# A change to a kernel

A Trainium2 kernel in Tile for eight cores. Each change is traced through the code before it is run; then its result is given, and at the end why.

## The inputs

From the reference program:

~~~python
D_MODEL = 1024
BATCH = 1
SEQ = 1024
DEPTH = 1
HEAD_DIM = 64
N_HEADS_MIX = 8
BRANCH_WIDTH = N_HEADS_MIX * HEAD_DIM
N_BRANCHES = 3
IDX_HEADS = 16
IDX_DIM = 64
TOPK_MAX = 256
Q_BLOCK = 128
D_FF = 4 * D_MODEL
LN_EPS = 1e-5
DEEPNORM_ALPHA = (2.0 * DEPTH) ** 0.25
DEEPNORM_BETA = (8.0 * DEPTH) ** -0.25
FORGET_BIAS_MEAN = 3.0
IN_SIZES = (
    BRANCH_WIDTH, BRANCH_WIDTH, BRANCH_WIDTH,
    IDX_HEADS * IDX_DIM, IDX_DIM, IDX_HEADS,
    BRANCH_WIDTH, BRANCH_WIDTH, BRANCH_WIDTH,
    N_HEADS_MIX,
    BRANCH_WIDTH, BRANCH_WIDTH, BRANCH_WIDTH,
    N_BRANCHES * D_MODEL,
)
V_SECTIONS = (2, 8, 12)
IN_COLS = sum(IN_SIZES)
kernel_name = 'hybrid_dsa_fox_stickbreak_gated_deepnorm'
_drawn_inputs = setup_float32
def setup_float32(seed: int = 0) -> dict:
    key = jax.random.key(0)
    ks = jax.random.split(key, 12)
    x = jax.random.normal(ks[0], (BATCH, SEQ, D_MODEL), jnp.float32)
    sec_keys = jax.random.split(ks[1], len(IN_SIZES))
    secs = []
    for i, size in enumerate(IN_SIZES):
        sc = D_MODEL ** -0.5 * (DEEPNORM_BETA if i in V_SECTIONS else 1.0)
        secs.append(jax.random.normal(sec_keys[i], (DEPTH, D_MODEL, size), jnp.float32) * sc)
    w_in = jnp.concatenate(secs, axis=-1)
    b_forget = FORGET_BIAS_MEAN + 0.5 * jax.random.normal(ks[2], (DEPTH, N_HEADS_MIX), jnp.float32)
    w_branch = jax.random.normal(ks[3], (DEPTH, N_BRANCHES, BRANCH_WIDTH, D_MODEL), jnp.float32) * (BRANCH_WIDTH ** -0.5 * DEEPNORM_BETA)
    w_out = jax.random.normal(ks[4], (DEPTH, D_MODEL, D_MODEL), jnp.float32) * (D_MODEL ** -0.5 * DEEPNORM_BETA)
    ln1_g = 1.0 + 0.05 * jax.random.normal(ks[5], (DEPTH, D_MODEL), jnp.float32)
    ln1_b = 0.02 * jax.random.normal(ks[6], (DEPTH, D_MODEL), jnp.float32)
    w_ff1 = jax.random.normal(ks[7], (DEPTH, D_MODEL, D_FF), jnp.float32) * (D_MODEL ** -0.5 * DEEPNORM_BETA)
    w_ff2 = jax.random.normal(ks[8], (DEPTH, D_FF, D_MODEL), jnp.float32) * (D_FF ** -0.5 * DEEPNORM_BETA)
    ln2_g = 1.0 + 0.05 * jax.random.normal(ks[9], (DEPTH, D_MODEL), jnp.float32)
    ln2_b = 0.02 * jax.random.normal(ks[10], (DEPTH, D_MODEL), jnp.float32)
    return {'x': x, 'w_in': w_in, 'b_forget': b_forget, 'w_branch': w_branch, 'w_out': w_out,
            'ln1_g': ln1_g, 'ln1_b': ln1_b, 'w_ff1': w_ff1, 'w_ff2': w_ff2,
            'ln2_g': ln2_g, 'ln2_b': ln2_b}
def setup_float32(seed=0):
    import zlib
    import numpy as np
    out = dict(_drawn_inputs(seed))
    spreads = {}
    factors = {'b_forget': 64.0, 'ln1_b': 2.736, 'ln2_b': 2.924}
    for name, (base, spread) in spreads.items():
        noise = np.random.default_rng([zlib.crc32(name.encode()), seed]).standard_normal(out[name].shape)
        drawn = base * np.exp(spread * noise) if base else spread * noise
        out[name] = __import__('jax').numpy.asarray(drawn.astype(out[name].dtype))
    for name, factor in factors.items():
        out[name] = (out[name] * factor).astype(out[name].dtype)
    return out
def setup_inputs():
    return {k: jnp.asarray(v).astype(jnp.bfloat16) for k, v in setup_float32(0).items()}
~~~

## The kernel

This version passes the check below.

~~~python
import concourse.bass as bass
from concourse import mybir
from concourse.replica_groups import get_cc_xor_peer_info
BF = mybir.dt.bfloat16
F32 = mybir.dt.float32
ACT = mybir.ActivationFunctionType
ALU = mybir.AluOpType
AX = mybir.AxisListType
ET = mybir.EngineType
NEG = -1.0e30
ALPHA = 2.0 ** 0.25
EPS = 1e-5
SCALE = 0.5 / ALPHA
N_BIS = 13
GROUPS = [list(range(8))]
def input_shard_spec():
    return {}
def kernel(tc, ins, outs):
    nc = tc.nc
    out = outs[0]
    x = ins["x"][0]
    w_in = ins["w_in"][0]
    w_branch = ins["w_branch"][0]
    pid = nc.partition_id()
    SYNC = mybir.DependencyInfo(mybir.DependencyClass.Sync, mybir.DependencyReason.DATA)
    dsp = bass.ds
    def wait_for(later, earlier):
        tc.add_manual_dep(later.ins, earlier.ins.name, SYNC, reason="prefetch order")
    from contextlib import ExitStack
    with ExitStack() as ctx:
        sb = ctx.enter_context(tc.sbuf_pool(name="sb", bufs=1))
        ps = ctx.enter_context(tc.psum_pool(name="ps", bufs=1))
        nc.scalar.preload_act_table_set("softplus")
        ctx.enter_context(tc.manual_schedule(engines={ET.PE, ET.DVE, ET.Activation}))
        def T(name, shape, dt=BF, tag=None, bufs=1):
            return sb.tile(list(shape), dt, name=name, tag=tag or name, bufs=bufs)
        def big(name):
            return ps.tile([128, 1024], F32, name=name, tag="pbig", bufs=1)
        def sm(name, shape=(128, 512), dt=F32):
            return ps.tile(list(shape), dt, name=name, tag="psm", bufs=6)
        def kslice(w, lo, n):
            return w[:, lo : lo + n].rearrange("(t p) c -> p t c", p=128)
        def headcols(base, n=64):
            return w_in[:, dsp(pid * n + base, n)].rearrange("(t p) c -> p t c", p=128)
        def exchange(dst, src, stream, gather=False):
            with tc.collective(replica_groups=GROUPS, shared_outs=[dst], sems=1, stream=stream) as cc:
                (recv,) = cc.sems
                if gather:
                    inc = cc.remote_dma_broadcast_einops(dst, src, remote_sem=recv, repeat="R p f -> S p R f")
                else:
                    inc = cc.remote_dma_broadcast_einops(dst, src, remote_sem=recv, rearrange="R p S f -> S p R f")
                cc.wait_inc(recv, inc, acquire=[dst])
        def mm(out_, lhsT, rhs, start, stop):
            return nc.tensor.matmul(out_, lhsT=lhsT, rhs=rhs, start=start, stop=stop, skip_group_check=True)
        wsm = T("wsm", [128, 8, 1112], tag="S3")
        WKI, WQK, WV, WG = 0, 128, 512, 728
        wqi = T("wqi", [128, 8, 128], tag="S1")
        xs = T("xs", [128, 8, 1024], tag="S4")
        for lo, n in ((0, 2), (2, 2), (4, 2), (6, 2)):
            nc.sync.dma_start(out=xs[:, lo : lo + n],
                              in_=x[lo * 128 : (lo + n) * 128].rearrange("(a p) c -> p a c", p=128))
            if lo == 0:
                nc.sync.dma_start(out=wqi[:], in_=headcols(1536, 128))
        nc.sync.dma_start(out=wsm[:, :, WKI : WKI + 64], in_=kslice(w_in, 2560, 64))
        nc.sync.dma_start(out=wsm[:, :, WV + 192 : WV + 200], in_=kslice(w_in, 4176, 8))
        nc.sync.dma_start(out=wsm[:, :, WV + 200 : WV + 216], in_=kslice(w_in, 2624, 16))
        for j, base in enumerate((1024, 3664, 5208)):
            nc.sync.dma_start(out=wsm[:, :, WV + 64 * j : WV + 64 * j + 64], in_=headcols(base))
        xown = T("xown", [128, 1024])
        xloads = []
        xloads.append(nc.sync.dma_start(out=xown[:], in_=x[dsp(pid * 128, 128), :]))
        for j, base in ((4, 4184), (5, 4696), (0, 0), (1, 512), (2, 2640), (3, 3152)):
            xloads.append(nc.sync.dma_start(out=wsm[:, :, WQK + 64 * j : WQK + 64 * j + 64], in_=headcols(base)))
        for j in range(3):
            xloads.append(nc.sync.dma_start(out=wsm[:, :, WG + 128 * j : WG + 128 * j + 128], in_=headcols(5720 + 1024 * j, 128)))
        gbl = T("gbl", [128, 2, 8])
        for j, nm in enumerate(("ln1_g", "ln1_b")):
            xloads.append(nc.sync.dma_start(out=gbl[:, j], in_=ins[nm][0].rearrange("(t p) -> p t", p=128)))
        bfb = T("bfb", [128, 8])
        xloads.append(nc.sync.dma_start(out=bfb[:], in_=ins["b_forget"][0].partition_broadcast(128)))
        def select(t_, op, fill, base, pattern, mult):
            nc.gpsimd.affine_select(out=t_, in_=t_, compare_op=op, fill=fill, base=base, pattern=pattern,
                                    channel_multiplier=mult)
        wz = T("wz", [128, 512])
        nc.vector.memset(wz[:], 0.0)
        identf = T("identf", [128, 128], F32)
        nc.gpsimd.memset(identf[:], 1.0)
        select(identf[:], ALU.is_equal, 0.0, 0, [[-1, 128]], 1)
        ident_ = T("ident", [128, 128])
        ident = ident_[:]
        caus = T("caus", [128, 1920], tag="H4")
        nc.vector.memset(caus[:, 0:1024], 0.0)
        nc.vector.memset(caus[:, 1024:1920], NEG)
        caus_i = nc.gpsimd.affine_select(out=caus[:, 896:1024], in_=caus[:, 896:1024], compare_op=ALU.is_ge, fill=NEG,
                                         base=0, pattern=[[-1, 128]], channel_multiplier=1)
        QF, KF, QA, KA, QS, KS = [T(n, [128, 1024]) for n in ("QF", "KF", "QA", "KA", "QS", "KS")]
        for t_ in (QA, KA):
            nc.vector.memset(t_[64:128], 0.0)
        for t_ in (QS, KS):
            for n in range(2):
                nc.scalar.copy(out=t_[64:128, 512 * n : 512 * n + 512], in_=wz[64:128])
        vall = T("vall", [128, 2, 8, 65])
        nc.vector.memset(vall[:, 0, :, 64:65], 1.0)
        nc.vector.tensor_copy(out=ident, in_=identf[:])
        def warm(k):
            wu = sm("wu")
            for _ in range(k):
                nc.tensor.matmul(wu[:], lhsT=wz[:, 0:128], rhs=wz[:], start=True, stop=True)
        warm(9)
        powt = T("powt", [128, N_BIS + 1], F32)
        for j in range(N_BIS + 1):
            nc.gpsimd.memset(powt[:, j : j + 1], 2.0 ** -(j + 1))
        io8 = T("io8", [128, 8], F32)
        for j in range(8):
            nc.gpsimd.memset(io8[:, j : j + 1], float(j + 1))
        slt = T("slt", [2, 8], F32)
        for h in range(8):
            nc.gpsimd.memset(slt[:, h : h + 1], 2.0 ** -(h + 1))
        for t_ in (QF, KF):
            nc.gpsimd.memset(t_[64:128], 0.0)
        nc.gpsimd.memset(QF[64:80], 1.0)
        nc.gpsimd.memset(KF[96:112], 1.0)
        kq = T("kq", [2, 2, 1024], tag="S6")
        kpb = T("kpb", [1, 1024], tag="nmo")
        for dst, pattern in ((kq[0:1, 0], [[8, 128], [0, 8]]), (kpb[:], [[0, 128], [1, 8]])):
            wait_for(nc.gpsimd.iota(dst, pattern=pattern, base=0, channel_multiplier=0,
                                    allow_small_or_imprecise_dtypes=True), caus_i)
        wait_for(nc.gpsimd.tensor_copy(out=kq[0:2, 1], in_=slt[:, dsp(pid, 1)].to_broadcast([2, 1024])), caus_i)
        ngD = T("ngD", [128, 512])
        nc.gpsimd.tensor_copy(out=ngD[:], in_=caus[:, 512:1024])
        xT = T("xT", [128, 8, 8, 128], tag="S2")
        def x_T(t):
            pt = sm("pt", (128, 1024), BF)
            for d in range(8):
                nc.tensor.transpose(pt[:, d * 128 : d * 128 + 128], xs[:, t, d * 128 : d * 128 + 128], ident)
            ptv = pt[:].rearrange("p (d s) -> p d s", d=8)
            nc.vector.tensor_copy(out=xT[:, t, 0:5], in_=ptv[:, 0:5])
            nc.scalar.copy(out=xT[:, t, 5:8], in_=ptv[:, 5:8])
        qis = T("qis", [128, 8, 128], tag="C3")
        qiT = T("qiT", [128, 8, 128], tag="A2")
        def qi_quarter(n):
            pq = sm("pqi", (128, 256))
            for d in range(8):
                mm(pq[:], wqi[:, d], xT[:, 2 * n : 2 * n + 2, d], d == 0, d == 7)
            nc.scalar.copy(out=qis[:, 2 * n : 2 * n + 2].rearrange("p a b -> p (a b)"), in_=pq[:])
        kio = T("kio", [128, 128], tag="kio")
        kiT = T("kiT", [128, 8, 128], tag="KIT")
        x_T(0)
        warm(1)
        x_T(1)
        warm(1)
        qi_quarter(0)
        for t in range(2, 8):
            x_T(t)
            if t == 5:
                qi_quarter(1)
        nc.vector.tensor_copy(out=wsm[:, :, WKI + 64 : WKI + 128], in_=wsm[:, :, WKI : WKI + 64])
        xoT = T("xoT", [128, 8, 128], tag="B2")
        nc.vector.tensor_copy(out=xoT[:].unsqueeze(1), in_=xT[:, dsp(pid, 1)])
        qi_quarter(2)
        qi_quarter(3)
        exchange(qiT[:], qis[:], "idx")
        pk = sm("pki", (128, 128))
        for d in range(8):
            nc.tensor.matmul(pk[:], lhsT=wsm[:, d, WKI : WKI + 128], rhs=xoT[:, d], start=d == 0, stop=d == 7)
        nc.vector.tensor_copy(out=kio[:], in_=pk[:])
        exchange(kiT[:], kio[:], "ki", gather=True)
        pw = sm("pw", (128, 16))
        for d in range(8):
            nc.tensor.matmul(pw[:], lhsT=xoT[:, d], rhs=wsm[:, d, WV + 200 : WV + 216], start=d == 0, stop=d == 7)
        wi = T("wi", [128, 16], F32)
        nc.vector.tensor_copy(out=wi[:], in_=pw[:])
        dg = T("dg", [128, 16, 128], tag="E4")
        for h in [h for h in range(16) if h // 2 not in (3, 6)]:
            (nc.vector if h < 6 else nc.gpsimd).tensor_scalar(out=dg[:, h], in0=ident, scalar1=wi[:, h : h + 1],
                                                              scalar2=None, op0=ALU.mult)
        va = T("va", [128, 8, 64])
        vf, vs = [vall[:, j] for j in range(2)]
        fw = T("fw", [128, 8, 8], F32)
        VAall = T("VAall", [128, 8, 512], tag="S4")
        def v_proj(t2):
            pv = sm("pv", (128, 400))
            for i in range(2):
                t = 2 * t2 + i
                for d in range(8):
                    ticks.append(mm(pv[:, 200 * i : 200 * i + 200], xT[:, t, d],
                                    wsm[:, d, WV : WV + 200], d == 0, d == 7))
            pvv = pv[:].rearrange("p (i c) -> p i c", i=2)
            ts = slice(2 * t2, 2 * t2 + 2)
            nc.scalar.copy(out=fw[:, ts], in_=pvv[:, :, 192:200])
            nc.scalar.copy(out=va[:, ts], in_=pvv[:, :, 0:64])
            for b_ in range(2):
                nc.scalar.copy(out=vall[:, b_, ts, 0:64], in_=pvv[:, :, 64 + 64 * b_ : 128 + 64 * b_])
        ticks = []
        st = T("st", [128, 16], F32)
        psc = [sm("psc%d" % n) for n in range(2)]
        pairs = [(0, hp) for hp in range(8)] + [(1, hp) for hp in (0, 3, 1, 2, 6, 4, 5, 7)]
        pooled = (3, 6, 9, 12)
        done = [0, 0]
        pool_adds = []
        rls = {}
        extrema = []
        def dots(i):
            n, hp = pairs[i]
            if i % 6 < 4:
                rl = T("rl", [128, 2, 512], tag="rl", bufs=4)
            else:
                rl = T("rl", [128, 2, 512], tag=("gt", "W8")[i % 2])
            rls[i] = rl
            two = i % 3 != 2
            p = None if two else big("pd")
            pds = [sm("pd%d" % o) for o in range(2)] if two else [p[:, 0:512], p[:, 512:1024]]
            for o in range(2):
                ticks.append(mm(pds[o][:] if two else pds[o], qiT[64 * o : 64 * o + 64, hp],
                                kiT[64 * o : 64 * o + 64, 4 * n : 4 * n + 4].rearrange("p a b -> p (a b)"), True, True))
            if two:
                if i in pooled:
                    for o in range(2):
                        nc.vector.tensor_scalar(out=rl[:, o], in0=pds[o][:], scalar1=0.0,
                                                scalar2=wi[:, 2 * hp + o : 2 * hp + o + 1], op0=ALU.max, op1=ALU.mult)
                    pool_adds.append(nc.gpsimd.tensor_tensor(out=rl[:, 0], in0=rl[:, 0], in1=rl[:, 1], op=ALU.add))
                    if extrema:
                        extrema.pop(0)()
                else:
                    on_act = i - 1 in pooled
                    if on_act:
                        nc.scalar.activation(out=rl[:, 0], in_=pds[0][:], func=ACT.Relu)
                    else:
                        nc.vector.tensor_scalar(out=rl[:, 0], in0=pds[0][:], scalar1=0.0, scalar2=None, op0=ALU.max)
                        if extrema:
                            extrema.pop(0)()
                    nc.scalar.activation(out=rl[:, 1], in_=pds[1][:], func=ACT.Relu)
            else:
                nc.scalar.activation(out=rl[:].rearrange("p a b -> p (a b)"), in_=p[:], func=ACT.Relu)
        def acc(i):
            n, hp = pairs[i]
            done[n] += 1
            parts = [(ident, 0)] if i in pooled else [(dg[:, 2 * hp + o], o) for o in range(2)]
            for w_, o in parts:
                mm(psc[n][:], w_, rls[i][:, o], done[n] == 1 and o == 0, done[n] == 8 and w_ is parts[-1][0])
            if done[n] == 8:
                for col, op in ((12 + n, ALU.min), (2 + n, ALU.max)):
                    extrema.append(lambda col=col, op=op: nc.vector.tensor_reduce(
                        out=st[:, col : col + 1], in_=psc[n][:], axis=AX.X, op=op))
        v_proj(0)
        for i in range(3):
            dots(i)
            if i == 0:
                dots0 = ticks[-1]
                for ld in xloads:
                    wait_for(ld, dots0)
        v_proj(1)
        for k in range(0, 16, 3):
            early = 3
            for i in range(k + 3, min(k + 3 + early, 16)):
                dots(i)
            for i in sorted(range(k, min(k + early, 16)), key=lambda i: i in pooled):
                acc(i)
        for e_ in extrema:
            e_()
        class _Later:
            def __getattr__(self, nm):
                def call(*a_, **k_):
                    i = getattr(nc.gpsimd, nm)(*a_, **k_)
                    wait_for(i, pool_adds[-1])
                    return i
                return call
        gp = _Later()
        def gsel(t_, op, fill_, base, pattern, mult):
            gp.affine_select(out=t_, in_=t_, compare_op=op, fill=fill_, base=base, pattern=pattern,
                             channel_multiplier=mult)
        ngT = T("ngT", [128, 128])
        ngTs = T("ngTs", [128, 128])
        gp.memset(ngT[:], 0.0)
        gp.memset(ngTs[:], 0.0)
        gsel(ngT[:], ALU.is_ge, NEG, 0, [[1, 128]], -1)
        gsel(ngTs[:], ALU.is_gt, NEG, 0, [[1, 128]], -1)
        ntri = T("ntri", [128, 128])
        gp.memset(ntri[:], -1.0)
        gsel(ntri[:], ALU.is_ge, 0.0, 0, [[-1, 128]], 1)
        utri = T("utri", [128, 128], F32)
        gp.memset(utri[:], 1.0)
        gsel(utri[:], ALU.is_ge, 0.0, 0, [[1, 128]], -1)
        onesf = T("onesf", [128, 128], F32)
        gp.memset(onesf[:], 1.0)
        nupp = T("nupp", [128, 128])
        gp.memset(nupp[:], -1.0)
        gsel(nupp[:], ALU.is_gt, 0.0, 0, [[1, 128]], -1)
        mone = T("mone", [128, 1], F32)
        gp.memset(mone[:], -1.0)
        blk = T("blk", [16, 2, 8])
        gp.memset(blk[:], 1.0)
        gsel(blk[:], ALU.is_equal, 0.0, 0, [[-8, 2], [-1, 8]], 1)
        blk2 = T("blk2", [128, 8])
        for p0 in (64, 96):
            gp.tensor_tensor(out=blk2[p0 : p0 + 16], in0=blk[:, 0], in1=blk[:, 1], op=ALU.add)
        nc.sync.dma_start(out=KA[80:81, :], in_=kq[0:1, 0])
        nc.sync.dma_start(out=KA[81:82, :], in_=kpb[0:1])
        nc.sync.dma_start(out=QA[80:82, :], in_=kq[0:2, 1])
        mhalf = T("mhalf", [128, 1], F32)
        gp.memset(mhalf[:], -0.5)
        for t2 in range(2, 4):
            v_proj(t2)
        exchange(VAall[:], va[:].rearrange("p a b -> p (a b)"), "va", gather=True)
        def headqk(j, qt, kt_, ns_=(0, 1)):
            for n in ns_:
                ns = slice(n * 512, n * 512 + 512)
                p = sm("pqk")
                for d in range(8):
                    ticks.append(mm(p[:], wsm[:, d, WQK + 128 * j : WQK + 128 * j + 128], xT[:, 4 * n : 4 * n + 4, d], d == 0, d == 7))
                nc.scalar.activation(out=qt[0:64, ns], in_=p[0:64], func=ACT.Copy, scale=0.125)
                nc.scalar.copy(out=kt_[0:64, ns], in_=p[64:128])
        headqk(2, QS, KS)
        QAo = T("QAo", [128, 8, 128], tag="B2")
        KAall = T("KAall", [128, 8, 1024], tag="S1")
        fb = T("fb", [128, 8, 8], F32)
        nc.gpsimd.tensor_tensor(out=fb[:], in0=fw[:], in1=bfb[:].unsqueeze(1).to_broadcast([128, 8, 8]), op=ALU.add)
        headqk(0, QA, KA)
        exchange(KAall[:], KA[:], "ka", gather=True)
        exchange(QAo[:], QA[:].rearrange("p (a b) -> p a b", a=8), "qa")
        sp = T("sp", [128, 8], F32)
        nc.scalar.activation(out=sp[:], in_=fb[:, :, dsp(pid, 1)].rearrange("p t o -> p (t o)"), func=ACT.Softplus,
                             scale=-1.0)
        pre = T("pre", [128, 8], F32)
        nc.gpsimd.memset(pre[:, 0:1], 0.0)
        for t in range(1, 8):
            nc.gpsimd.tensor_tensor(out=pre[:, t : t + 1], in0=pre[:, t - 1 : t], in1=sp[:, t - 1 : t], op=ALU.add)
        def rows_split(src, eng, nm):
            hb = T("hb" + nm, [128, 8])
            h16 = T("h16" + nm, [128, 16], F32)
            eng.tensor_copy(out=hb[:], in_=src)
            eng.tensor_copy(out=h16[:, 0:8], in_=hb[:])
            eng.tensor_tensor(out=h16[:, 8:16], in0=src, in1=hb[:], op=ALU.subtract)
            return h16
        def rows_T(h16):
            pT = sm("pT", (16, 128))
            nc.tensor.transpose(pT[:], h16[:], identf[:])
            return pT
        def rows_put(pT, dst, p0):
            rw = T("rw%d" % p0, [128, 128])
            nc.scalar.copy(out=rw[p0 : p0 + 16], in_=pT[:])
            for a in (0, 4):
                nc.gpsimd.tensor_tensor(out=dst[p0 : p0 + 16, 128 * a : 128 * a + 512].rearrange("p (a b) -> p a b", a=4),
                                        in0=rw[p0 : p0 + 16].unsqueeze(1).to_broadcast([16, 4, 128]),
                                        in1=blk2[p0 : p0 + 16, a : a + 4].unsqueeze(2).to_broadcast([16, 4, 128]), op=ALU.mult)
        lps = T("lps", [128, 12, 512], tag="S8")
        def stick_z(pz, c, kt, q0, last):
            diag = kt >= 4 * c
            mm(pz[:, q0:512], KS[:, kt * 128 : kt * 128 + 128], QS[:, 512 * c + q0 : 512 * c + 512], True,
               last and not diag)
            if diag:
                mm(pz[:, q0 : q0 + 128], ident, ngTs[:], False, last)
        def stick_sp(c, kts):
            for kt in kts:
                q0 = max(0, kt - 4 * c) * 128
                pz = sm("pzs")
                mm(pz[:, q0:512], KS[:, kt * 128 : kt * 128 + 128], QS[:, 512 * c + q0 : 512 * c + 512], True, True)
                nc.scalar.activation(out=lps[:, 4 * c + kt, q0:512], in_=pz[:, q0:512], func=ACT.Softplus)
                if kt >= 4 * c:
                    blk_ = lps[:, 4 * c + kt, q0 : q0 + 128]
                    nc.gpsimd.affine_select(out=blk_, in_=blk_, compare_op=ALU.is_gt, fill=0.0, base=0,
                                            pattern=[[1, 128]], channel_multiplier=-1)
        stick_sp(0, (3, 2, 1, 0))
        headqk(1, QF, KF, (0,))
        stick_sp(1, (7, 6, 5, 4))
        headqk(1, QF, KF, (1,))
        pc = sm("pc", (128, 8))
        nc.tensor.matmul(pc[:], lhsT=utri[:], rhs=sp[:], start=True, stop=False)
        nc.tensor.matmul(pc[:], lhsT=onesf[:], rhs=pre[:], start=False, stop=True)
        negc = T("negc", [128, 8], F32)
        nc.scalar.copy(out=negc[:], in_=pc[:])
        h16c = rows_split(negc[:], nc.gpsimd, "c")
        stick_sp(1, (3, 2, 1, 0))
        sc = T("sc", [128, 1024], F32, tag="F4")
        junk = T("junk", [128, 1024], tag="rl", bufs=4)
        cnt = T("cnt", [128, N_BIS], F32)
        cl = T("cl", [128, N_BIS], F32)
        mid = T("mid", [128, N_BIS + 1], F32)
        steps = T("steps", [128, N_BIS + 1], F32)
        base = T("base", [128, N_BIS + 1], F32)
        dlt = T("dlt", [128, N_BIS + 1], F32)
        v8 = T("v8", [128, 8], F32)
        oh = T("oh", [128, 8], F32)
        nmo = T("nmo", [128, 1024], tag="nmo")
        V = nc.vector
        V.tensor_tensor(out=st[:, 0:1], in0=st[:, 12:13], in1=st[:, 13:14], op=ALU.min)
        V.tensor_tensor(out=st[:, 3:4], in0=st[:, 2:3], in1=st[:, 3:4], op=ALU.max)
        for n in range(2):
            V.scalar_tensor_tensor(out=sc[:, 512 * n : 512 * n + 512], in0=psc[n][:], scalar=st[:, 0:1],
                                   in1=caus[:, dsp(896 + 512 * n - pid * 128, 512)], op0=ALU.subtract, op1=ALU.add)
        V.tensor_tensor(out=st[:, 1:2], in0=st[:, 3:4], in1=st[:, 0:1], op=ALU.subtract)
        V.tensor_scalar(out=steps[:], in0=powt[:], scalar1=st[:, 1:2], scalar2=None, op0=ALU.mult)
        V.tensor_copy(out=mid[:, 0:1], in_=steps[:, 0:1])
        V.tensor_scalar(out=junk[:], in0=sc[:], scalar1=mid[:, 0:1], scalar2=None, op0=ALU.is_ge, op1=ALU.add,
                        accum_out=cnt[:, 0:1])
        nc.gpsimd.tensor_tensor(out=base[:, 0:1], in0=mid[:, 0:1], in1=steps[:, 1:2], op=ALU.subtract)
        for j in range(N_BIS):
            V.tensor_scalar(out=dlt[:, j : j + 1], in0=cnt[:, j : j + 1], scalar1=255.5, scalar2=steps[:, j : j + 1],
                            op0=ALU.is_ge, op1=ALU.mult)
            if j < N_BIS - 1:
                V.scalar_tensor_tensor(out=junk[:], in0=sc[:], scalar=dlt[:, j : j + 1],
                                       in1=base[:, j : j + 1].to_broadcast([128, 1024]), op0=ALU.subtract,
                                       op1=ALU.is_ge, accum_out=cnt[:, j + 1 : j + 2])
                nc.gpsimd.tensor_tensor(out=mid[:, j + 1 : j + 2], in0=base[:, j : j + 1], in1=dlt[:, j : j + 1], op=ALU.add)
                nc.gpsimd.tensor_tensor(out=base[:, j + 1 : j + 2], in0=mid[:, j + 1 : j + 2],
                                        in1=steps[:, j + 2 : j + 3], op=ALU.subtract)
            else:
                V.tensor_tensor(out=mid[:, j + 1 : j + 2], in0=base[:, j : j + 1], in1=dlt[:, j : j + 1], op=ALU.add)
        lastm, lasts = mid[:, N_BIS : N_BIS + 1], steps[:, N_BIS : N_BIS + 1]
        V.tensor_tensor(out=st[:, 6:7], in0=lastm, in1=lasts, op=ALU.add)
        vv = T("vv", [128, 1024], F32, tag="H4")
        V.scalar_tensor_tensor(out=cl[:], in0=cnt[:], scalar=255.5, in1=cnt[:], op0=ALU.is_lt, op1=ALU.mult)
        V.scalar_tensor_tensor(out=vv[:], in0=sc[:], scalar=st[:, 6:7], in1=sc[:], op0=ALU.is_lt, op1=ALU.mult)
        V.tensor_tensor(out=st[:, 5:6], in0=lastm, in1=lasts, op=ALU.subtract)
        V.tensor_reduce(out=st[:, 7:8], in_=cl[:], axis=AX.X, op=ALU.max)
        V.max(out=v8[:], in_=vv[:])
        V.tensor_scalar(out=st[:, 8:9], in0=st[:, 7:8], scalar1=-1.0, scalar2=256.0, op0=ALU.mult, op1=ALU.add)
        V.tensor_scalar(out=st[:, 9:10], in0=st[:, 8:9], scalar1=8.0, scalar2=None, op0=ALU.min)
        V.scalar_tensor_tensor(out=oh[:], in0=io8[:], scalar=st[:, 9:10], in1=v8[:], op0=ALU.is_equal, op1=ALU.mult,
                               accum_out=st[:, 10:11])
        V.tensor_tensor(out=st[:, 11:12], in0=st[:, 10:11], in1=st[:, 5:6], op=ALU.max)
        topk_done = V.tensor_scalar(out=nmo[:], in0=sc[:], scalar1=st[:, 11:12], scalar2=NEG, op0=ALU.is_lt, op1=ALU.mult)
        OFS = T("OFS", [128, 8, 128], tag="C3")
        gs = T("gs", [128, 8, 384], tag="W8")
        gt = T("gt", [128, 8, 384])
        sstate = {}
        stick_order = [(1, 7), (0, 3), (1, 6), (1, 5), (0, 2), (1, 4), (1, 3), (0, 1), (1, 2), (1, 1), (0, 0), (1, 0)]
        as2 = T("as2", [128, 2, 512], tag="KIT")
        for c, kt in stick_order:
            if kt < 4 * c + 3:
                lq0 = max(0, kt + 1 - 4 * c) * 128
                i = nc.gpsimd.tensor_tensor(out=lps[:, 4 * c + kt, lq0:512], in0=lps[:, 4 * c + kt, lq0:512],
                                            in1=lps[:, 4 * c + kt + 1, lq0:512], op=ALU.add)
                wait_for(i, topk_done)
        def stick_a(c, kt):
            def go():
                if not sstate:
                    sstate["po"] = sm("pos")
                q0 = max(0, kt - 4 * c) * 128
                lq0 = max(0, kt + 1 - 4 * c) * 128
                first = kt == 4 * c + 3
                pz = sm("pzs2")
                stick_z(pz, c, kt, q0, False)
                mm(pz[:, q0:512], ntri[:], lps[:, 4 * c + kt, q0:512], False, first)
                if not first:
                    mm(pz[:, lq0:512], nupp[:], lps[:, 4 * c + kt + 1, lq0:512], False, True)
                sstate["n"] = sstate.get("n", 0) + 1
                as_ = as2[:, sstate["n"] % 2]
                sstate[c, kt] = (as_, q0)
                nc.scalar.activation(out=as_[:, q0:512], in_=pz[:, q0:512], func=ACT.Exp)
            return go
        def stick_b(c, kt):
            def go():
                po = sstate["po"]
                as_, q0 = sstate[c, kt]
                for j in range(q0 // 128, 4):
                    i = 4 * c + j
                    ticks.append(mm(po[:, 64 * i : 64 * i + 64], as_[:, j * 128 : j * 128 + 128], vs[:, kt, 0:64],
                                    i == 7 and kt == 7, c == 1 and kt == 0 and j == 3))
                if c == 1 and kt == 0:
                    nc.vector.tensor_scalar(out=OFS[:, :, 64:128], in0=po[:].rearrange("p (j d) -> p j d", j=8), scalar1=SCALE,
                                            scalar2=None, op0=ALU.mult)
            return go
        fstate = {}
        def fox_a(c, kt):
            def go():
                if kt == 0:
                    fstate[c] = sm("pof", (128, 260))
                q0 = max(0, kt - 4 * c) * 128
                pz = sm("pzf")
                diag = kt >= 4 * c
                mm(pz[:, q0:512], KF[:, kt * 128 : kt * 128 + 128], QF[:, 512 * c + q0 : 512 * c + 512], True, not diag)
                if diag:
                    mm(pz[:, q0 : q0 + 128], ident, ngT[:], False, True)
                pf = T("pf", [128, 512], tag="pf", bufs=4)
                fstate[c, kt] = (pf, q0)
                nc.scalar.activation(out=pf[:, q0:512], in_=pz[:, q0:512], func=ACT.Exp)
            return go
        def fox_b(c, kt):
            def go():
                po = fstate[c]
                pf, q0 = fstate[c, kt]
                nk = 4 * c + 4
                pov = po[:].rearrange("p (j d) -> p j d", j=4)
                for j in range(q0 // 128, 4):
                    ticks.append(mm(pov[:, j], pf[:, j * 128 : j * 128 + 128], vf[:, kt], kt == 0 and j == 0,
                                    kt == nk - 1))
                if kt == nk - 1:
                    rc = T("rc", [128, 4], F32, tag="rc", bufs=2)
                    nc.vector.reciprocal(out=rc[:], in_=pov[:, :, 64])
                    nc.vector.scalar_tensor_tensor(out=OFS[:, 4 * c : 4 * c + 4, 0:64], in0=pov[:, :, 0:64], scalar=SCALE,
                                                   in1=rc[:].unsqueeze(2).to_broadcast([128, 4, 64]), op0=ALU.mult,
                                                   op1=ALU.mult)
            return go
        nf = T("nf", [128, 8], F32)
        nfp = T("nfp", [128, 4], F32)
        fox_jobs = []
        for r in range(8):
            w = 128 * (r + 1)
            for i, lo in enumerate(range(0, w, 512)):
                fox_jobs.append((r, i, lo, min(w, lo + 512)))
        def fox_max(job):
            r, i, lo, hi = job
            p = sm("pmf")
            diag = hi == 128 * (r + 1)
            mm(p[:, 0 : hi - lo], QF[:, r * 128 : r * 128 + 128], KF[:, lo:hi], True, True)
            dst = nf[:, r : r + 1] if r < 4 or i else nfp[:, r - 4 : r - 3]
            if diag:
                nc.vector.tensor_tensor_reduce(out=p[:, 0 : hi - lo], in0=p[:, 0 : hi - lo], in1=ngD[:, 512 - (hi - lo) : 512],
                                               scale=-1.0, scalar=-NEG, op0=ALU.add, op1=ALU.min, accum_out=dst)
            else:
                nc.vector.tensor_reduce(out=dst, in_=p[:, 0 : hi - lo], axis=AX.X, op=ALU.max, negate=True)
        def gate(u):
            n, br = u // 3, u % 3
            pg = sm("pg")
            for d in range(8):
                ticks.append(mm(pg[:], wsm[:, d, WG + 128 * br : WG + 128 * br + 128], xT[:, 4 * n : 4 * n + 4, d],
                                d == 0, d == 7))
            nc.scalar.activation(out=gs[:, 4 * n : 4 * n + 4, 128 * br : 128 * br + 128],
                                 in_=pg[:].rearrange("p (a b) -> p a b", a=4), func=ACT.Tanh, scale=0.5)
        fill = []
        def fox_fin():
            V.tensor_tensor(out=nf[:, 4:8], in0=nf[:, 4:8], in1=nfp[:], op=ALU.min)
            sstate["h16f"] = rows_split(nf[:], nc.vector, "f")
        def fox_rows():
            rows_put(rows_T(sstate["h16f"]), QF, 96)
        def gate_send():
            exchange(gt[:], gs[:], "gate")
        NG = 4
        mx = [(0.25, lambda job=job: fox_max(job)) for job in fox_jobs]
        def maxima(k):
            for _ in range(k):
                if mx:
                    fill.append(mx.pop(0))
        for t in range(NG, 6):
            fill.append((2.1, lambda t=t: gate(t)))
            maxima(3)
        fill.append((0, gate_send))
        def chain(tiles, a, b, lag, ca, cb):
            r = []
            for i in range(len(tiles) + lag):
                step = []
                if i >= lag:
                    step.append((cb, b(*tiles[i - lag])))
                if i < len(tiles):
                    step.append((ca, a(*tiles[i])))
                r.append(step)
            return r
        fox = chain([(0, 0), (0, 1), (0, 2), (0, 3)] + [(1, k) for k in range(8)], fox_a, fox_b, 3, 0.35, 0.12)
        stick = chain(stick_order, stick_a, stick_b, 2, 0.9, 0.12)
        for i, step in enumerate(stick):
            maxima(1)
            if i == 5:
                fill.append((0, fox_fin))
            if i == 7:
                fill.append((0.1, fox_rows))
            fill += step
            for _ in range(2 if i > 8 else 1 if i > 7 else 0):
                if fox:
                    fill += fox.pop(0)
        for step in fox:
            fill += step
        owed = [0.0]
        def run(us):
            owed[0] += us
            while fill and owed[0] > 0:
                cost, f = fill.pop(0)
                f()
                owed[0] -= cost
        OA2 = T("OA2", [128, 4, 128])
        OAq = T("OAq", [128, 8, 64])
        na = T("na", [128, 8], F32)
        sums = T("sums", [128, 8], F32)
        rca = T("rca", [128, 8], F32)
        poa = sm("poa")
        LS, P, PT = {}, {}, {}
        PT2 = T("PT2", [128, 2, 8, 128], tag="H4")
        def dsa_logits(h):
            p = big("pl")
            for n in range(2):
                ns = slice(n * 512, n * 512 + 512)
                ticks.append(mm(p[:, ns], QAo[:, h], KAall[:, h, ns], True, True))
            LS[h] = T("ls_", [128, 1024], F32, tag=("E4", "F4")[h % 2])
            nc.vector.tensor_tensor_reduce(out=LS[h][:], in0=p[:], in1=nmo[:], scale=-1.0, scalar=-NEG,
                                           op0=ALU.add, op1=ALU.min, accum_out=na[:, h : h + 1])
        def dsa_exp(h):
            P[h] = T("pa", [128, 1024], tag="rl", bufs=4)
            nc.scalar.activation(out=P[h][:], in_=LS[h][:], func=ACT.Exp, scale=-1.0, bias=na[:, h : h + 1],
                                 accum_out=sums[:, h : h + 1])
        def dsa_T(h, evac=nc.vector.tensor_copy):
            pt = sm("ptd", (128, 1024), BF)
            for kt in range(8):
                nc.tensor.transpose(pt[:, kt * 128 : kt * 128 + 128], P[h][:, kt * 128 : kt * 128 + 128], ident)
            PT[h] = PT2[:, h % 2]
            evac(out=PT[h].rearrange("p a b -> p (a b)"), in_=pt[:])
        def dsa_av(h):
            for kt in range(8):
                ticks.append(mm(poa[:, 64 * h : 64 * h + 64], PT[h][:, kt], VAall[:, h, 64 * kt : 64 * kt + 64],
                                h == 0 and kt == 0, h == 7 and kt == 7))
        def dsa_recip(g):
            hs = slice(4 * g, 4 * g + 4)
            nc.vector.reciprocal(out=rca[:, hs], in_=sums[:, hs])
        def dsa_out(g):
            hs = slice(4 * g, 4 * g + 4)
            if not g:
                dsa_recip(g)
            nc.vector.scalar_tensor_tensor(out=OAq[:, hs], in0=poa[:, 256 * g : 256 * g + 256].rearrange("p (a b) -> p a b", a=4),
                                           scalar=SCALE, in1=rca[:, hs].unsqueeze(2).to_broadcast([128, 4, 64]),
                                           op0=ALU.mult, op1=ALU.mult)
        def dsa_outT(g, evac=nc.vector.tensor_copy):
            pt = sm("pto2", (128, 256), BF)
            for j in range(2):
                nc.tensor.transpose(pt[:, j * 128 : j * 128 + 128],
                                    OAq[:, 4 * g + 2 * j : 4 * g + 2 * j + 2].rearrange("p a b -> p (a b)"), ident)
            evac(out=OA2[:, 2 * g : 2 * g + 2].rearrange("p a b -> p (a b)"), in_=pt[:])
        OFq = T("OFq", [128, 8, 128], tag="A2")
        for t in range(NG):
            gate(t)
            if t == 0:
                rows_put(rows_T(h16c), KF, 64)
        dsa_logits(0)
        rem = sum(c_ for c_, _ in fill)
        share = rem / 12
        run(share)
        dsa_exp(0)
        for h in range(6):
            dsa_logits(h + 1)
            run(share if h < 5 else 1e9)
            if h == 5:
                exchange(OFq[:], OFS[:], "fs")
            if h:
                dsa_av(h - 1)
            dsa_T(h, nc.scalar.copy if h < 1 else nc.vector.tensor_copy)
            dsa_exp(h + 1)
            if h < 5:
                run(share)
            if h == 4:
                dsa_out(0)
        def fetch(dst, src, at=None):
            i = nc.sync.dma_start(out=dst, in_=src)
            if at is not None:
                wait_for(i, ticks[min(at, len(ticks) - 1)])
            return i
        w1 = [T("w1_%d" % j, [128, 8, 1024], tag=tg) for j, tg in enumerate(("S7", "S8", "S4", "S2"))]
        w1s = ins["w_ff1"][0].rearrange("(t p) c -> p t c", p=128)
        wo = T("wo", [128, 8, 1024], tag="S6")
        wos = ins["w_out"][0].rearrange("(t p) c -> p t c", p=128)
        wbfs = T("wbfs", [128, 8, 1024], tag="S5")
        wba = T("wba", [128, 4, 1024], tag="W8")
        for j, p0 in ((1, 0), (2, 64)):
            for q in range(2):
                fetch(wbfs[p0 : p0 + 64, 4 * q : 4 * q + 4],
                      w_branch[j].rearrange("(h p) c -> p h c", p=64)[:, 4 * q : 4 * q + 4], 32)
        for q in range(4):
            fetch(wo[:, 2 * q : 2 * q + 2], wos[:, 2 * q : 2 * q + 2], 36 + q)
        for q in range(4):
            fetch(w1[0][:, 2 * q : 2 * q + 2], w1s[:, 2 * q : 2 * q + 2, 0:1024], 130 + 8 * q)
        for q in range(2):
            fetch(wba[:, 2 * q : 2 * q + 2], w_branch[0].rearrange("(h p) c -> p h c", p=128)[:, 2 * q : 2 * q + 2])
        for q in range(4):
            fetch(w1[3][:, 2 * q : 2 * q + 2], w1s[:, 2 * q : 2 * q + 2, 3072:4096])
        mg = [T("mg%d" % j, [128, 1024], tag="rl", bufs=4) for j in range(3)]
        def gated(p, br, b0, nb):
            nc.vector.scalar_tensor_tensor(out=mg[br][:, b0 * 128 : (b0 + nb) * 128].rearrange("p (a b) -> p a b", a=nb),
                                           in0=gt[:, b0 : b0 + nb, br * 128 : br * 128 + 128], scalar=1.0,
                                           in1=p.rearrange("p (a b) -> p a b", a=nb), op0=ALU.add, op1=ALU.mult)
        def add_fs(n):
            ns = slice(n * 512, n * 512 + 512)
            nc.gpsimd.tensor_tensor(out=mg[1][:, ns], in0=mg[1][:, ns], in1=mg[2][:, ns], op=ALU.add)
        pys = {}
        pycols = ((0, 512), (512, 256), (768, 256))
        def py_init(n):
            lo, w = pycols[n]
            pys[n] = sm("py%d" % n, (128, w))
            mm(pys[n][:], ident, xown[:, lo : lo + w], True, False)
        OFSr = T("OFSr", [128, 8, 128], tag="QF")
        def merge_fs(b0, nb, pfs, hs=range(8)):
            for h in hs:
                for b_ in range(nb):
                    for o in range(2):
                        c0 = 128 * (b0 + b_)
                        mm(pfs[o][:, 128 * b_ : 128 * b_ + 128], wbfs[64 * o : 64 * o + 64, h, c0 : c0 + 128],
                           OFSr[64 * o : 64 * o + 64, h], h == 0 and b_ == 0, h == 7 and b_ == nb - 1)
        dsa_logits(7)
        py_init(0)
        send_tick = ticks[-1]
        dsa_T(6, nc.scalar.copy)
        pt = sm("pto3", (128, 1024), BF)
        for h in range(8):
            nc.tensor.transpose(pt[:, h * 128 : h * 128 + 128], OFq[:, h], ident)
        for hh in range(2):
            nc.vector.tensor_copy(out=OFSr[:, 4 * hh : 4 * hh + 4].rearrange("p a b -> p (a b)"),
                                  in_=pt[:, 512 * hh : 512 * hh + 512])
        dsa_av(5)
        dsa_outT(0)
        dsa_exp(7)
        pfs = [sm("pfs%d" % o)[:] for o in range(2)]
        merge_fs(0, 4, pfs)
        dsa_av(6)
        dsa_T(7, nc.scalar.copy)
        for o in range(2):
            gated(pfs[o], 1 + o, 0, 4)
        add_fs(0)
        pfb = big("pfb")
        pfs = [pfb[:, 512 * o : 512 * o + 256] for o in range(2)]
        merge_fs(4, 2, pfs)
        dsa_recip(1)
        gated(pfs[0], 1, 4, 2)
        dsa_av(7)
        dsa_out(1)
        gated(pfs[1], 2, 4, 2)
        pfs = [sm("pfs%d" % o)[:, 0:256] for o in range(2)]
        merge_fs(6, 2, pfs, range(6))
        dsa_outT(1, nc.scalar.copy)
        merge_fs(6, 2, pfs, range(6, 8))
        puas = [sm("pua%d" % n)[:] for n in range(2)]
        def up_a(n, js):
            for b_ in range(4):
                for j in js:
                    c0 = 512 * n + 128 * b_
                    mm(puas[n][:, 128 * b_ : 128 * b_ + 128], wba[:, j, c0 : c0 + 128], OA2[:, j], j == 0 and b_ == 0,
                       j == 3 and b_ == 3)
        for o in range(2):
            gated(pfs[o], 1 + o, 6, 2)
        add_fs(1)
        up_a(0, (0, 1))
        mT = T("mT", [128, 8, 128], tag="B2")
        up_a(0, (2, 3))
        up_a(1, range(4))
        for n in range(2):
            for i in range(2):
                gated(puas[n][:, 256 * i : 256 * i + 256], 0, 4 * n + 2 * i, 2)
            for i in range(2):
                b0 = 4 * n + 2 * i
                cs = slice(128 * b0, 128 * b0 + 256)
                nc.vector.tensor_tensor(out=mT[:, b0 : b0 + 2].rearrange("p a b -> p (a b)"), in0=mg[0][:, cs],
                                        in1=mg[1][:, cs], op=ALU.add)
        late = []
        w2 = []
        for j, tg in enumerate(("S3", "S1", "S5", "S6")):
            w2.append(T("w2_%d" % j, [128, 8, 1024], tag=tg))
            src = ins["w_ff2"][0][j * 1024 : (j + 1) * 1024].rearrange("(t p) c -> p t c", p=128)
            for q in range(4):
                late.append(fetch(w2[j][:, 2 * q : 2 * q + 2], src[:, 2 * q : 2 * q + 2]))
            if j == 0:
                for jj in (1, 2):
                    for q in range(4):
                        late.append(fetch(w1[jj][:, 2 * q : 2 * q + 2],
                                          w1s[:, 2 * q : 2 * q + 2, 1024 * jj : 1024 * jj + 1024]))
        for i in late[4:]:
            wait_for(i, send_tick)
        lng, lngi = [], []
        for nm, tg in (("ln1_g", "KF"), ("ln1_b", "QA"), ("ln2_g", "QS"), ("ln2_b", "KS")):
            t_ = T(nm, [128, 1024], tag=tg)
            lngi.append(nc.sync.dma_start(out=t_[:], in_=ins[nm][0].partition_broadcast(128)))
            lng.append(t_)
        for i in lngi:
            wait_for(i, send_tick)
        bs1 = T("bs1", [128, 3, 6], F32)
        py_init(1)
        py_init(2)
        def stats(bs, q, p, lo):
            nc.vector.bn_stats(out=bs[:, q], in_=p[:, lo : lo + 256])
        for n, ds_ in ((0, range(4)), (1, range(4)), (2, range(4)), (0, range(4, 8)), (1, range(4, 8)), (2, range(4, 8))):
            lo, w = pycols[n]
            for d in ds_:
                mm(pys[n][:], mT[:, d], wo[:, d, lo : lo + w], False, d == 7)
            if 7 in ds_:
                nc.vector.bn_stats(out=bs1[:, n], in_=pys[n][:])
        def aggr(bs, nm, eps):
            mv = T("mv" + nm, [128, 6], F32)
            nc.vector.bn_aggr(out=mv[:, 0:2], in_=bs[:])
            nc.vector.tensor_scalar(out=mv[:, 2:3], in0=mv[:, 1:2], scalar1=eps, scalar2=None, op0=ALU.add)
            pw_ = nc.gpsimd.tensor_tensor(out=mv[:, 3:4], in0=mv[:, 2:3], in1=mhalf[:], op=ALU.pow)
            return mv, pw_
        gbT = T("gbT", [128, 2, 8], F32)
        nc.gpsimd.tensor_copy(out=gbT[:], in_=gbl[:])
        mv1, pow1 = aggr(bs1, "1", EPS / ALPHA**2)
        xn = T("xn", [128, 1024], tag="rl", bufs=4)
        nc.vector.tensor_scalar(out=mv1[:, 4:5], in0=mv1[:, 0:1], scalar1=-1.0, scalar2=None, op0=ALU.mult)
        for n in (1, 2):
            lo, w = pycols[n]
            nc.scalar.activation(out=xn[:, lo : lo + w], in_=pys[n][:], func=ACT.Identity, scale=1.0, bias=mv1[:, 4:5])
        nc.vector.tensor_scalar(out=xn[:, 0:512], in0=pys[0][:], scalar1=mv1[:, 0:1], scalar2=None, op0=ALU.subtract)
        for lo, hi in ((0, 128), (128, 512), (512, 1024)):
            nc.vector.tensor_scalar(out=xn[:, lo:hi], in0=xn[:, lo:hi], scalar1=mv1[:, 3:4], scalar2=None, op0=ALU.mult)
        x1T = T("x1T", [128, 8, 128], tag="KA")
        warm(8)
        pts = {}
        for ds_ in ((0, 1), (2,), (3, 4, 6), (5, 7)):
            pt = sm("ptx", (128, 512), BF)
            for j, d in enumerate(ds_):
                pts[d] = pt[:, j * 128 : j * 128 + 128]
        for d in range(8):
            nc.tensor.transpose(pts[d], xn[:, d * 128 : d * 128 + 128], ident)
        for d in range(8):
            if d in (2, 5, 7):
                nc.scalar.activation(out=x1T[:, d], in_=pts[d], func=ACT.Identity, scale=gbT[:, 0, d : d + 1],
                                     bias=gbT[:, 1, d : d + 1])
            else:
                nc.vector.tensor_scalar(out=x1T[:, d], in0=pts[d], scalar1=gbT[:, 0, d : d + 1],
                                        scalar2=gbT[:, 1, d : d + 1], op0=ALU.mult, op1=ALU.add)
        x1b = T("x1b", [128, 1024], tag="A2")
        nc.vector.tensor_tensor(out=x1b[:], in0=xn[:], in1=lng[0][:], op=ALU.mult)
        wait_for(nc.gpsimd.tensor_scalar(out=lng[1][:], in0=lng[1][:], scalar1=ALPHA, scalar2=None, op0=ALU.mult), pow1)
        nc.vector.scalar_tensor_tensor(out=x1b[:], in0=x1b[:], scalar=ALPHA, in1=lng[1][:], op0=ALU.mult, op1=ALU.add)
        hT = T("hT", [128, 32, 128], tag="W8")
        for g in range(8):
            ph = sm("ph")
            for d in range(8):
                for j in range(4):
                    f = 4 * g + j
                    mm(ph[:, j * 128 : j * 128 + 128], w1[f // 8][:, d, (f % 8) * 128 : (f % 8) * 128 + 128], x1T[:, d],
                       d == 0 and j == 0, d == 7 and j == 3)
            hr = T("hr", [128, 512], tag="pf", bufs=4)
            nc.scalar.activation(out=hr[:], in_=ph[:], func=ACT.Relu)
            nc.vector.tensor_tensor(out=hT[:, 4 * g : 4 * g + 4].rearrange("p a b -> p (a b)"), in0=hr[:], in1=hr[:],
                                    op=ALU.mult)
        bs2 = T("bs2", [128, 4, 6], F32)
        p2 = []
        for lo, n in ((0, 512), (512, 256), (768, 256)):
            p = sm("py2", (128, n))
            p2 += [p[:, l_ : l_ + 256] for l_ in range(0, n, 256)]
            mm(p[:], ident, x1b[:, lo : lo + n], True, False)
            for f in range(32):
                mm(p[:], hT[:, f], w2[f // 8][:, f % 8, lo : lo + n], False, f == 31)
            for l_ in range(0, n, 256):
                stats(bs2, (lo + l_) // 256, p, l_)
        mv2, _ = aggr(bs2, "2", EPS)
        xn2 = T("xn2", [128, 1024], tag="rl", bufs=4)
        ob = T("ob", [128, 1024], tag="C3")
        every = [T("every%d" % k, [128, 8, 256], tag=tg) for k, tg in enumerate(("S7", "S8", "S4", "S2"))]
        def centre(q):
            cs = slice(q * 256, q * 256 + 256)
            nc.vector.scalar_tensor_tensor(out=xn2[:, cs], in0=p2[q], scalar=mv2[:, 0:1], in1=lng[2][:, cs],
                                           op0=ALU.subtract, op1=ALU.mult)
        def finish(q):
            cs = slice(q * 256, q * 256 + 256)
            nc.vector.scalar_tensor_tensor(out=ob[:, cs], in0=xn2[:, cs], scalar=mv2[:, 3:4], in1=lng[3][:, cs],
                                           op0=ALU.mult, op1=ALU.add)
        centre(0)
        centre(1)
        finish(0)
        finish(1)
        for q in (2, 3):
            centre(q)
            finish(q)
        NP = 4
        W = 1024 // NP
        with tc.collective(replica_groups=GROUPS, shared_outs=[e_[:] for e_ in every], sems=NP, stream="idx") as cc:
            for arm in tc.SwitchCoreId([ET.Pool], n=128):
                me = arm.logical % 8
                if me:
                    peer = get_cc_xor_peer_info(arm.logical, me)
                    for k in range(NP):
                        cc.remote_dma(every[k][:, me], ob[:, W * k : W * k + W], remote_sem=cc.sems[k], pid=peer.peer_pid,
                                      routing_id=peer.peer_routing_id, dma_engine_mask=peer.peer_dma_mask)
                else:
                    cc.wait_entry_barrier(synchronizes=[e_[:] for e_ in every])
                    total = sum(bin(get_cc_xor_peer_info(arm.logical + r, r).peer_dma_mask).count("1") for r in range(1, 8))
                    for k in range(NP):
                        cc.wait_inc(cc.sems[k], total, acquire=[every[k][:]])
        with tc.If(pid == 0):
            nc.sync.dma_start(out=out[0, 0:128, 0:768], in_=ob[:, 0:768])
            for k in range(NP):
                nc.sync.dma_start(out=out[0, 128:1024, W * k : W * k + W].rearrange("(r i) f -> i r f", i=128),
                                  in_=every[k][:, 1:8])
            nc.sync.dma_start(out=out[0, 0:128, 768:1024], in_=ob[:, 768:1024])
~~~

## The check

Each version is built for the chip and then run in the instruction-level simulator with its race detector on. The run must end, and the outputs must be finite and agree with the reference within bounds. A version can fail by a data race, a semaphore race, a deadlock, NaN or inf, wrong values, a read of memory that it has not written, or a refusal by the build. The simulator fills memory that was never written with NaN and refuses most reads of bytes that still belong to an earlier tile. Tile gives a tile its slot at its first write; tiles of one tag take their slots in the order in which the code first writes them, while other ready work may be reordered; a deadlock over slots is found when the kernel is built. The race detector takes semaphore waits and drains, with what follows from them, as order. Queue order serves between TensorE's matmuls and transposes, except in the row-tile case below; on another engine it does not order a compute instruction's write after an earlier compute instruction's read, whatever the distance. It also counts as data races, when nothing orders them, two engines on one PSUM bank and 32-partition quadrant, reads included; two matmuls from different row tiles of one tiling mode into one bank and quadrant; and two Pool instructions in which different Q7 cores both read or both write the same 16 partitions, the cores being counted from each operand's start partition. A wait on an engine's compute instruction covers its earlier compute instructions. Most reads of SBUF or PSUM bytes last written under another tensor's name are refused, padding included.

## Change 1, to the kernel above

~~~diff
--- before.py
+++ after.py
@@ -526,7 +526,7 @@
             rows_put(rows_T(sstate["h16f"]), QF, 96)
         def gate_send():
             exchange(gt[:], gs[:], "gate")
-        NG = 4
+        NG = 5
         mx = [(0.25, lambda job=job: fox_max(job)) for job in fox_jobs]
         def maxima(k):
             for _ in range(k):
~~~

### Trace

1. The diff has one hunk. `NG = 4` becomes `NG = 5`. `NG` is used twice: `for t in range(NG, 6)`, which builds `fill`, and `for t in range(NG)`, which issues gates directly before `dsa_logits(0)`. Touched through them: the places of `gate(4)` (a `pg` tile under tag "psm", a write of `gs`, eight entries in `ticks`) and the number of `maxima(3)` calls, hence the order of the `fox_max` jobs that write `nf` and `nfp`.

2. First question: does `gs` stay complete before it is sent? `gate(u)` uses `n, br = u // 3, u % 3`, so `gate(4)` writes `gs[:, 4:8, 128:256]`. It now runs in the direct loop after gates 0 to 3, and `gate(5)` writes `gs[:, 4:8, 256:384]` from `fill`. `fill.append((0, gate_send))` still comes after the `range(NG, 6)` loop, so all six blocks precede the exchange. This closes.

3. Could the extra direct gate exhaust the PSUM slots? `pg` is allocated, filled by eight matmuls and read by one `activation(... ACT.Tanh ...)` before the next. `poa` is created by a `tile()` call, but its first write is in `dsa_av(0)`, later than the gate loop. The fifth gate takes one of six "psm" slots, and its own evacuation frees it. No cycle appears here.

4. Do the prefetch waits move? `fetch` uses indices 32, 36 to 39 and 130 to 154 of `ticks`. `v_proj` alone appends 16 per token tile pair, 64 in all, `dots` appends 2 for each of 16, and `headqk(2, ...)` and `headqk(0, ...)` add 16 each: 64 + 32 + 16 + 16 = 128, and `headqk(1, ...)` brings it to 144. Index 154 falls in the second gate, 144 + 8 to 144 + 15, which keeps its place. `gate(4)` starts at 144 + 32 = 176, so none of the named indices changes. `send_tick` is the last tick at its point either way. This closes.

5. Now the maxima. `fox_jobs` has one job for each of r = 0..3 (width at most 512) and two for each of r = 4..7, that is 4 + 8 = 12. The order is (0,0), (1,0), (2,0), (3,0), (4,0), (4,1), (5,0), (5,1), (6,0), (6,1), (7,0), (7,1). Each goes into `fill` through `maxima`.

6. Before the change: `range(4, 6)` calls `maxima(3)` twice, 6 jobs. The stick loop calls `maxima(1)` at the head of each step, so i = 0..5 adds 6 more, 12 in all. At i = 5 the append of `fox_fin` follows that call, so it stands exactly after the twelfth job.

7. After: `range(5, 6)` runs once, for `gate(5)`, and queues 3 jobs. Steps i = 0..5 queue 6 more, 9 in all, ending with (6,0). Then `if i == 5: fill.append((0, fox_fin))` queues the final step. Jobs (6,1), (7,0) and (7,1) come at i = 6, 7 and 8, behind it. `run` takes `fill.pop(0)` strictly in order, and its cost only decides how many are popped.

8. What does `fox_fin` read? `V.tensor_tensor(out=nf[:, 4:8], in0=nf[:, 4:8], in1=nfp[:], op=ALU.min)`. The writers are `dst = nf[:, r : r + 1] if r < 4 or i else nfp[:, r - 4 : r - 3]`. Job (6,1) writes `nf[:, 6]`, (7,0) writes `nfp[:, 3]`, and (7,1) writes `nf[:, 7]`. None of the three has been emitted. Could another line fill them? `nf` and `nfp` have their own tags (default tag is the name) with one buffer each, and neither gets a memset. Could scheduling put the jobs ahead? DVE is listed in `manual_schedule(engines={ET.PE, ET.DVE, ET.Activation})`, and a dependency tracker sees the later writes as writes after a read, which holds them behind. So the read meets unwritten bytes on every schedule.

9. The consequences: column 7 takes the minimum of two unwritten values, NaN fill in this simulator. `rows_split(nf[:], nc.vector, "f")` copies it into `hb` and `h16`, `rows_T` transposes it through the PE against `identf`, and `rows_put` writes `QF[96:112]`. In addition, at i = 7 `fox_rows` is queued before job (7,1) at i = 8, so that last maximum would read a `QF` already carrying the correction rows.

10. Weighing: the gate move itself is sound; the loss of one `maxima(3)` call is the fault. The first thing met is the DVE minimum in `fox_fin` reading `nf[:, 6:8]` and `nfp[:, 3]`, never written, certain on every schedule. NaN in the softmax exponents is its follow-on, and the misordered job (7,1) also comes after that minimum. The forecast is a failure by a read of unwritten memory, with NaN as the nearest alternative label.

Verdict before the run: it reads memory that it has not written, or goes out of bounds (chance of passing: 2 in 100).

### Result

The version read memory that it had not written, or went out of bounds.

~~~text
concourse.bass_interp.WorkerFailure: Worker process crashed during simulation: 2 (exit code 1), 3 (exit code 1), 5 (exit code 1), 7 (exit code 1), 8 (exit code 1)
Worker 2 raised RuntimeError: Attempt to read data for sbuf tensor nf_914 (id: 92) accessed memory that's partially uninitialized
(The other workers' errors are in this exception's `raised`, and on stderr.)
~~~

## Trying a fix

Steps 7 and 8 found this fault: the message's sbuf tensor `nf_914` is `nf`, partly uninitialized because columns 6 and 7 are unwritten when `fox_fin` reads it. The single pass for `gate(5)` must queue six jobs, which restores the order of all twelve.

~~~diff
--- before.py
+++ after.py
@@ -535,5 +535,5 @@
         for t in range(NG, 6):
             fill.append((2.1, lambda t=t: gate(t)))
-            maxima(3)
+            maxima(6)
         fill.append((0, gate_send))
         def chain(tiles, a, b, lag, ca, cb):
~~~

One pass queues 6 jobs and stick steps 0 to 5 queue 6 more, so all 12 precede `fox_fin` and `fox_rows`. `gate(4)` stays in the direct loop. `rem` falls by 2.1, so `share` falls by 0.175 and the cuts between `run` calls move; a changed order could meet a PSUM slot deadlock. Each short-lived tile is still evacuated by its own job, and at most `poa`, `pos` and one `pof` stay long, so that risk is small. Chance of passing: 93 in 100.

The patched version passed the check.

The run confirms that all 12 maxima now precede `fox_fin` and that no slot deadlock is built; it was not run on a chip. The patch cures the fault and keeps `NG = 5`. It gives up some spread: six `fox_max` jobs stand in a row after `gate(5)` where three stood. `maxima(1)` in the stick loop is another place to mend, with two jobs per step for three of the steps 0 to 5; that was not run.

## Why change 1 failed

The rule is the check's refusal of unwritten reads, applied to the queue order of the code. With `NG = 4`, two `maxima(3)` calls gave 6 jobs and the `maxima(1)` calls of stick steps 0 to 5 gave 6 more, 12 ahead of the minimum; with `NG = 5` one `maxima(3)` call is lost and 9 remain.

A chip would also lack those maxima and take whatever bytes SBUF holds there into the exponent shift in `QF`; a finite shift largely cancels through `rc`, but a huge or NaN one ruins the rows.

The trace in hindsight. The forecast of the failure was right. Steps 5 to 8 decided it and hold: 12 jobs, 12 queued ahead of `fox_fin` before the change, 9 after it, and 12 again in the patched version. Step 4's ticks also recount: 64 + 32 + 16 + 16 = 128, then 144, and `gate(4)` from 176.

The failing run settles that the unwritten read is met before any NaN in an output. It never reached step 9's path through `rows_split` and `rows_put`. The second disorder there, job (7,1) queued after `fox_rows`, did not show in a run of its own. Its late result would have had no reader, since `fox_fin` had already read `nf`. The patched version lacks it, since all 12 jobs precede both `fox_fin` and `fox_rows`.

To carry over. When a constant sets the trip count of a loop that also queues side work, recount how many of those jobs stand ahead of the step that consumes their results.
